# First block: part of the LRU output projection moved into the attention head loop, with attention values kept in one PSUM bank

A Trainium2 kernel in raw Bass, reviewed for correctness before it was run.

## The reference

~~~python
import math
import jax, jax.numpy as jnp
from jax import lax
import numpy as np
D_MODEL = 1024
BATCH = 1
SEQ = 512
DEPTH = 1
CHUNK = 64
MIX_WIDTH = D_MODEL
LRU_WIDTH = MIX_WIDTH // 2
ATT_WIDTH = MIX_WIDTH - LRU_WIDTH
LRU_BLOCKS = 8
LRU_BLOCK_W = LRU_WIDTH // LRU_BLOCKS
CONV_W = 4
LRU_C = 8.0
ATT_HEADS = 8
ATT_HEAD_DIM = ATT_WIDTH // ATT_HEADS
Q_BLOCK = 128
D_FF = -(-8 * D_MODEL // (3 * 256)) * 256
IN_COLS = 2 * LRU_WIDTH + 3 * ATT_WIDTH
EPS = 1e-6
def rms_norm(x, g):
    xf = x.astype(jnp.float32)
    xf = xf * lax.rsqrt(jnp.mean(xf * xf, axis=-1, keepdims=True) + EPS)
    return xf.astype(x.dtype) * g
def causal_depthwise_conv(x, w, b):
    s = x.shape[1]
    xp = jnp.pad(x, ((0, 0), (CONV_W - 1, 0), (0, 0)))
    y = b
    for i in range(CONV_W):
        y = y + xp[:, i:i + s, :] * w[i]
    return y
def block_diag_linear(x, w, b):
    bsz, s, _ = x.shape
    xb = x.reshape(bsz, s, LRU_BLOCKS, LRU_BLOCK_W)
    y = jnp.einsum('bsnc,ncd->bsnd', xb, w) + b
    return y.reshape(bsz, s, LRU_WIDTH)
def rg_lru(x, w_rg, b_rg, w_ig, b_ig, lam):
    r = jax.nn.sigmoid(block_diag_linear(x, w_rg, b_rg).astype(jnp.float32))
    i = jax.nn.sigmoid(block_diag_linear(x, w_ig, b_ig).astype(jnp.float32))
    log_a = -LRU_C * r * jax.nn.softplus(-lam.astype(jnp.float32))
    a = jnp.exp(log_a)
    mult = jnp.sqrt(-jnp.expm1(2.0 * log_a))
    bterm = mult * (i * x.astype(jnp.float32))
    def combine(e1, e2):
        a1, b1 = e1
        a2, b2 = e2
        return a1 * a2, a2 * b1 + b2
    _, h = lax.associative_scan(combine, (a, bterm), axis=1)
    return h.astype(x.dtype)
def stick_breaking_attention(q, k, v):
    bsz, s, h, dh = q.shape
    nb = s // Q_BLOCK
    scale = 1.0 / math.sqrt(dh)
    qb = q.reshape(bsz, nb, Q_BLOCK, h, dh).transpose(1, 0, 2, 3, 4)
    key_pos = jnp.arange(s)
    def one_block(args):
        q_blk, blk = args
        z = jnp.einsum('bqhd,bkhd->bhqk', q_blk, k).astype(jnp.float32) * scale
        t = blk * Q_BLOCK + jnp.arange(Q_BLOCK)
        mask = key_pos[None, :] < t[:, None]
        log_beta = jax.nn.log_sigmoid(z)
        log_1mb = jnp.where(mask, jax.nn.log_sigmoid(-z), 0.0)
        suffix = lax.cumsum(log_1mb, axis=3, reverse=True) - log_1mb
        att = jnp.where(mask, jnp.exp(log_beta + suffix), 0.0)
        return jnp.einsum('bhqk,bkhd->bqhd', att.astype(v.dtype), v)
    out = lax.map(one_block, (qb, jnp.arange(nb)))
    return out.transpose(1, 0, 2, 3, 4).reshape(bsz, s, h, dh)
def first_inputs(seed: int = 0) -> dict:
    key = jax.random.key(seed)
    ks = jax.random.split(key, 20)
    f32 = jnp.float32
    nrm = lambda k, shp, sc: jax.random.normal(k, shp, f32) * sc
    gain = lambda k, shp: 1.0 + 0.05 * jax.random.normal(k, shp, f32)
    x = jax.random.normal(ks[0], (BATCH, SEQ, D_MODEL), f32)
    u = jax.random.uniform(ks[9], (DEPTH, LRU_WIDTH), f32, 0.9, 0.999)
    a0 = u ** (1.0 / LRU_C)
    lru_lambda = jnp.log(a0) - jnp.log1p(-a0)
    return {
        "x": x,
        "norm_mix": gain(ks[1], (DEPTH, D_MODEL)),
        "w_in": nrm(ks[2], (DEPTH, D_MODEL, IN_COLS), D_MODEL ** -0.5),
        "conv_w": nrm(ks[3], (DEPTH, CONV_W, LRU_WIDTH), CONV_W ** -0.5),
        "conv_b": nrm(ks[4], (DEPTH, LRU_WIDTH), 0.01),
        "w_rg": nrm(ks[5], (DEPTH, LRU_BLOCKS, LRU_BLOCK_W, LRU_BLOCK_W), LRU_BLOCK_W ** -0.5),
        "b_rg": nrm(ks[6], (DEPTH, LRU_BLOCKS, LRU_BLOCK_W), 0.01),
        "w_ig": nrm(ks[7], (DEPTH, LRU_BLOCKS, LRU_BLOCK_W, LRU_BLOCK_W), LRU_BLOCK_W ** -0.5),
        "b_ig": nrm(ks[8], (DEPTH, LRU_BLOCKS, LRU_BLOCK_W), 0.01),
        "lru_lambda": lru_lambda,
        "norm_lru_out": gain(ks[10], (DEPTH, LRU_WIDTH)),
        "norm_att_out": gain(ks[11], (DEPTH, ATT_WIDTH)),
        "w_out": nrm(ks[12], (DEPTH, MIX_WIDTH, D_MODEL), MIX_WIDTH ** -0.5),
        "norm_ffn": gain(ks[13], (DEPTH, D_MODEL)),
        "w_ffn_in": nrm(ks[14], (DEPTH, D_MODEL, 2 * D_FF), D_MODEL ** -0.5),
        "w_ffn_out": nrm(ks[15], (DEPTH, D_FF, D_MODEL), D_FF ** -0.5),
        "norm_final": gain(ks[16], (D_MODEL,)),
    }
def first_block(x, norm_mix, w_in, conv_w, conv_b, w_rg, b_rg, w_ig, b_ig, lru_lambda,
              norm_lru_out, norm_att_out, w_out, norm_ffn, w_ffn_in, w_ffn_out, norm_final):
    bsz, s, _ = x.shape
    for l in range(DEPTH):
        h = rms_norm(x, norm_mix[l])
        u = jnp.einsum('bsd,de->bse', h, w_in[l])
        o = 0
        lru_x = u[..., o:o + LRU_WIDTH]; o += LRU_WIDTH
        lru_g = u[..., o:o + LRU_WIDTH]; o += LRU_WIDTH
        q = u[..., o:o + ATT_WIDTH].reshape(bsz, s, ATT_HEADS, ATT_HEAD_DIM); o += ATT_WIDTH
        k = u[..., o:o + ATT_WIDTH].reshape(bsz, s, ATT_HEADS, ATT_HEAD_DIM); o += ATT_WIDTH
        v = u[..., o:o + ATT_WIDTH].reshape(bsz, s, ATT_HEADS, ATT_HEAD_DIM)
        xc = causal_depthwise_conv(lru_x, conv_w[l], conv_b[l])
        hl = rg_lru(xc, w_rg[l], b_rg[l], w_ig[l], b_ig[l], lru_lambda[l])
        y_lru = jax.nn.gelu(lru_g) * hl
        y_att = stick_breaking_attention(q, k, v).reshape(bsz, s, ATT_WIDTH)
        y = jnp.concatenate([rms_norm(y_lru, norm_lru_out[l]),
                             rms_norm(y_att, norm_att_out[l])], axis=-1)
        x = x + jnp.einsum('bse,ed->bsd', y, w_out[l])
        h2 = rms_norm(x, norm_ffn[l])
        gu = jnp.einsum('bsd,df->bsf', h2, w_ffn_in[l])
        x = x + jnp.einsum('bsf,fd->bsd', jax.nn.silu(gu[..., :D_FF]) * gu[..., D_FF:], w_ffn_out[l])
    return rms_norm(x, norm_final)
CONV_WIDTH = D_MODEL // 2
CONV_GROUPS = 8
CONV_K = 3
ATTN_HEADS = 8
HEAD_DIM = 64
ATTN_WIDTH = ATTN_HEADS * HEAD_DIM
N_BRANCH = 2
FFN_HIDDEN = 2816
FFN_CONV_K = 3
IN_SPLITS = (CONV_WIDTH, CONV_WIDTH, CONV_WIDTH, ATTN_WIDTH, ATTN_WIDTH, ATTN_WIDTH, ATTN_HEADS, N_BRANCH * D_MODEL)
IN_WIDTH = sum(IN_SPLITS)
def rms_norm_2(x, g):
    x32 = x.astype(jnp.float32)
    y = x32 * lax.rsqrt(jnp.mean(x32 * x32, axis=-1, keepdims=True) + EPS)
    return y.astype(x.dtype) * g
def causal_dwconv(x, w):
    K = w.shape[0]
    S = x.shape[1]
    xp = jnp.pad(x, ((0, 0), (K - 1, 0), (0, 0)))
    y = xp[:, K - 1:K - 1 + S, :] * w[K - 1]
    for k in range(K - 1):
        y = y + xp[:, k:k + S, :] * w[k]
    return y
def forgetting_attention(q, k, v, log_f):
    B, S, H, hd = q.shape
    scale = 1.0 / np.sqrt(hd).astype(np.float32)
    F = jnp.cumsum(log_f, axis=1).transpose(0, 2, 1)
    qh = q.transpose(0, 2, 1, 3).astype(jnp.float32) * scale
    kh = k.transpose(0, 2, 1, 3).astype(jnp.float32)
    vh = v.transpose(0, 2, 1, 3).astype(jnp.float32)
    nb = S // Q_BLOCK
    q_blocks = qh.reshape(B, H, nb, Q_BLOCK, hd).transpose(2, 0, 1, 3, 4)
    fq_blocks = F.reshape(B, H, nb, Q_BLOCK).transpose(2, 0, 1, 3)
    k_pos = jnp.arange(S)
    def one_block(args):
        q_blk, fq_blk, i = args
        q_pos = i * Q_BLOCK + jnp.arange(Q_BLOCK)
        s = jnp.einsum('bhqd,bhkd->bhqk', q_blk, kh) + fq_blk[..., None] - F[:, :, None, :]
        s = jnp.where(k_pos[None, :] <= q_pos[:, None], s, -jnp.inf)
        p = jax.nn.softmax(s, axis=-1)
        return jnp.einsum('bhqk,bhkd->bhqd', p, vh)
    o = lax.map(one_block, (q_blocks, fq_blocks, jnp.arange(nb)))
    o = o.transpose(1, 0, 3, 2, 4).reshape(B, S, H * hd)
    return o.astype(q.dtype)
def second_inputs(seed: int = 0) -> dict:
    key = jax.random.key(seed)
    ks = jax.random.split(key, 16)
    f32 = jnp.float32
    L = DEPTH
    x = jax.random.normal(ks[0], (BATCH, SEQ, D_MODEL), f32)
    norm_mix_g = 1.0 + 0.02 * jax.random.normal(ks[1], (L, D_MODEL), f32)
    w_in = jax.random.normal(ks[2], (L, D_MODEL, IN_WIDTH), f32) * D_MODEL ** -0.5
    b_f = 2.0 + 0.5 * jax.random.normal(ks[3], (L, ATTN_HEADS), f32)
    b_gate = 0.02 * jax.random.normal(ks[4], (L, N_BRANCH * D_MODEL), f32)
    conv_mix_w = jax.random.normal(ks[5], (L, CONV_K, CONV_WIDTH), f32) * CONV_K ** -0.5
    w_out_conv = jax.random.normal(ks[6], (L, CONV_WIDTH, D_MODEL), f32) * CONV_WIDTH ** -0.5
    w_out_attn = jax.random.normal(ks[7], (L, ATTN_WIDTH, D_MODEL), f32) * ATTN_WIDTH ** -0.5
    w_o = jax.random.normal(ks[8], (L, D_MODEL, D_MODEL), f32) * D_MODEL ** -0.5
    norm_ffn_g = 1.0 + 0.02 * jax.random.normal(ks[9], (L, D_MODEL), f32)
    w_up = jax.random.normal(ks[10], (L, D_MODEL, 2 * FFN_HIDDEN), f32) * D_MODEL ** -0.5
    conv_ffn_w = jax.random.normal(ks[11], (L, FFN_CONV_K, 2 * FFN_HIDDEN), f32) * FFN_CONV_K ** -0.5
    w_down = jax.random.normal(ks[12], (L, FFN_HIDDEN, D_MODEL), f32) * FFN_HIDDEN ** -0.5
    norm_f_g = 1.0 + 0.02 * jax.random.normal(ks[13], (D_MODEL,), f32)
    return {"x": x, "norm_mix_g": norm_mix_g, "w_in": w_in, "b_f": b_f, "b_gate": b_gate,
            "conv_mix_w": conv_mix_w, "w_out_conv": w_out_conv, "w_out_attn": w_out_attn,
            "w_o": w_o, "norm_ffn_g": norm_ffn_g, "w_up": w_up, "conv_ffn_w": conv_ffn_w,
            "w_down": w_down, "norm_f_g": norm_f_g}
def second_block(x, norm_mix_g, w_in, b_f, b_gate, conv_mix_w, w_out_conv, w_out_attn,
              w_o, norm_ffn_g, w_up, conv_ffn_w, w_down, norm_f_g):
    B, S, _ = x.shape
    split_idx = list(np.cumsum(IN_SPLITS)[:-1])
    for l in range(DEPTH):
        h = rms_norm_2(x, norm_mix_g[l])
        proj = h @ w_in[l]
        cb, cc, cin, q, k, v, f_logit, g_logit = jnp.split(proj, split_idx, axis=-1)
        u = causal_dwconv(cc * cin, conv_mix_w[l])
        y_conv = (cb * u) @ w_out_conv[l]
        log_f = jax.nn.log_sigmoid((f_logit + b_f[l]).astype(jnp.float32))
        o = forgetting_attention(q.reshape(B, S, ATTN_HEADS, HEAD_DIM),
                                 k.reshape(B, S, ATTN_HEADS, HEAD_DIM),
                                 v.reshape(B, S, ATTN_HEADS, HEAD_DIM), log_f)
        y_attn = o @ w_out_attn[l]
        gates = jax.nn.sigmoid(g_logit + b_gate[l])
        g_conv, g_attn = jnp.split(gates, 2, axis=-1)
        x = x + (g_conv * y_conv + g_attn * y_attn) @ w_o[l]
        h = rms_norm_2(x, norm_ffn_g[l])
        up = causal_dwconv(h @ w_up[l], conv_ffn_w[l])
        a, b = jnp.split(up, 2, axis=-1)
        x = x + (jax.nn.silu(a) * b) @ w_down[l]
    return rms_norm_2(x, norm_f_g)
def setup_inputs(seed=0):
    out = dict(first_inputs(seed))
    for name, value in second_inputs(seed + 1).items():
        if name != "x":
            out[name + "_2"] = value
    return out
def reference(
    x, norm_mix, w_in, conv_w, conv_b, w_rg, b_rg, w_ig, b_ig, lru_lambda, norm_lru_out,
    norm_att_out, w_out, norm_ffn, w_ffn_in, w_ffn_out, norm_final, norm_mix_g_2, w_in_2, b_f_2,
    b_gate_2, conv_mix_w_2, w_out_conv_2, w_out_attn_2, w_o_2, norm_ffn_g_2, w_up_2,
    conv_ffn_w_2, w_down_2, norm_f_g_2,
):
    x = first_block(
        x, norm_mix, w_in, conv_w, conv_b, w_rg, b_rg, w_ig, b_ig, lru_lambda, norm_lru_out,
        norm_att_out, w_out, norm_ffn, w_ffn_in, w_ffn_out, norm_final,
    )
    return second_block(
        x, norm_mix_g_2, w_in_2, b_f_2, b_gate_2, conv_mix_w_2, w_out_conv_2, w_out_attn_2,
        w_o_2, norm_ffn_g_2, w_up_2, conv_ffn_w_2, w_down_2, norm_f_g_2,
    )
_drawn_inputs = setup_inputs
def setup_inputs(seed=0):
    import zlib
    import numpy as np
    out = dict(_drawn_inputs(seed))
    spreads = {}
    factors = {'b_rg': 8.0,
     'b_ig': 8.0,
     'norm_mix_g_2': 2.859,
     'b_gate_2': 8.0,
     'norm_ffn_g_2': 12.461,
     'norm_f_g_2': 7.704}
    for name, (base, spread) in spreads.items():
        noise = np.random.default_rng([zlib.crc32(name.encode()), seed]).standard_normal(out[name].shape)
        drawn = base * np.exp(spread * noise) if base else spread * noise
        out[name] = __import__('jax').numpy.asarray(drawn.astype(out[name].dtype))
    for name, factor in factors.items():
        out[name] = (out[name] * factor).astype(out[name].dtype)
    return out
~~~

## The kernel before

This version passed the check below.

Parts that the change does not touch are left out, as marked.

~~~python
from contextlib import ExitStack
import concourse.bass as bass
from concourse import mybir
F32 = mybir.dt.float32
F32R = mybir.dt.float32r
BF16 = mybir.dt.bfloat16
ALU = mybir.AluOpType
ACT = mybir.ActivationFunctionType
P = 128
TOKENS = 512
D = 1024
DC = D // P
TB = TOKENS // P
WIDTH = 512
WC = WIDTH // P
HEADS = 8
HD = WIDTH // HEADS
FF = 2816
FC = FF // P
EPS = 1e-6
SCALE = HD ** -0.5
MASKED = -1e30
SLAB = 2048
COLS_A = SLAB // DC
ROWS_B = SLAB // WIDTH
FFN_STEPS = FF // COLS_A
CAUSAL = sum(TOKENS - P * b for b in range(TB))
KEY_AT = [512, 128, 1024, 0]
QUERY_AT = [896, 1024, 512, 0]
QUERY_ORDER = [3, 2, 0, 1]
ROWS = [("norm_mix", 8), ("norm_ffn", 8), ("norm_final", 8), ("conv_w", 16), ("conv_b", 4), ("b_rg", 4),
        ("b_ig", 4), ("lru_lambda", 4), ("norm_lru_out", 4), ("norm_att_out", 4), ("norm_mix_g_2", 8),
        ("b_gate_2", 16), ("conv_mix_w_2", 12), ("norm_ffn_g_2", 8)]
AT = {}
_n = 0
FIRST_ROWS = ROWS[0][1]
for _name, _rows in ROWS:
    AT[_name] = _n
    _n += _rows
NROWS = _n
LRU_HEAD = 0
TAP_ROWS = 3 * 2 * FC // 2
SLABS = []
def _add(w, kind, k0, nk, c0, nc_):
    SLABS.append((w, kind, k0, nk, c0, nc_))
    return len(SLABS) - 1
def _cols_a(w, c0, n):
    first = len(SLABS)
    for j in range(n // COLS_A):
        _add(w, "A", 0, DC, c0 + j * COLS_A, COLS_A)
    return first
def _down(w):
    first = len(SLABS)
    for half in range(2):
        for k0 in range(0, FC, ROWS_B):
            _add(w, "B", k0, min(ROWS_B, FC - k0), half * WIDTH, WIDTH)
    return first
S_LX = _cols_a("w_in", 0, WIDTH)
S_LG = _cols_a("w_in", WIDTH, WIDTH)
S_Q = _cols_a("w_in", 2 * WIDTH, WIDTH)
S_K = _cols_a("w_in", 3 * WIDTH, WIDTH)
S_V = _add("w_in", "B", 0, ROWS_B, 4 * WIDTH, WIDTH)
_add("w_in", "B", ROWS_B, ROWS_B, 4 * WIDTH, WIDTH)
S_OUT_LRU = _add("w_out", "B", 0, WC, 0, WIDTH)
_add("w_out", "B", 0, WC, WIDTH, WIDTH)
S_OUT_ATT = _add("w_out", "B", WC, WC, 0, WIDTH)
_add("w_out", "B", WC, WC, WIDTH, WIDTH)
S_FFN = len(SLABS)
# ... lines 69 to 71 left out
S_DOWN = _down("w_ffn_out")
F_AT = 6 * WIDTH
# ... lines 74 to 78 left out
S_CC = _cols_a("w_in_2", WIDTH, WIDTH)
S_CIN = _cols_a("w_in_2", 2 * WIDTH, WIDTH)
S_CB = _cols_a("w_in_2", 0, WIDTH)
S_GC = _cols_a("w_in_2", F_AT + HEADS, D)
S_OC2 = _add("w_out_conv_2", "B", 0, WC, 0, WIDTH)
_add("w_out_conv_2", "B", 0, WC, WIDTH, WIDTH)
S_GA = _cols_a("w_in_2", F_AT + HEADS + D, D)
# ... lines 86 to 88 left out
S_UP = len(SLABS)
# ... lines 90 to 93 left out
N_SLABS = len(SLABS)
DOWN_SLABS = (N_SLABS - S_DOWN2) // 2
GROUP = []
_g = -1
for _s in range(N_SLABS):
    _inner = (_s in (S_V + 1, S_V2 + 1)
              or any(f <= _s < f + 2 * DOWN_SLABS and (_s - f) % DOWN_SLABS for f in (S_DOWN, S_DOWN2)))
    _g += not _inner
    GROUP.append(_g)
def src_count(q):
    return q + 1 - (WC if q >= C_M2 else 0)
def bank_of(g):
    return 4 * (g % 2)
def head_bank(h):
    return 5 - 3 * (h % 2)
def pair_bank(c):
    return c % 2
def _shares_count(g):
    s = GROUP.index(g)
    return s < S_LG or S_Q <= s < S_FFN or S_K2 <= s < S_GC or S_OC2 <= s < S_GA or S_OA2 <= s < S_O2
EVICTED_BEFORE = [sum(_shares_count(k) for k in range(g)) for g in range(GROUP[-1] + 1)]
def freed(g):
    s = GROUP.index(g)
    if S_LG <= s < S_Q:
        return "lg_ready", 2 * (s - S_LG + 1)
    if S_FFN <= s < S_DOWN:
        return ("ffn_up" if (s - S_FFN) % 2 else "ffn_gate"), 2 * ((s - S_FFN) // 2 + 1)
    if S_DOWN <= s < S_K2:
        return "src_ready", src_count(C_MIX2 + WC * ((s - S_DOWN) // DOWN_SLABS + 1) - 1)
    if S_GC <= s < S_OC2:
        return "gate_pre", 2 * (s - S_GC + 1)
    if S_GA <= s < S_OA2:
        return "gate_pre", DC + 2 * (s - S_GA + 1)
# ... lines 127 to 135 left out
SQ_FIRST = [0, 8, 12, 16, 24, 25, 40]
SQ_DONE = [8, 12, 16, 24, 39, 40, 48]
RSTD_AT = [0, 1, 2, 0, 1, 2, 0]
TURN = [0, 1, 2, 3, 5, 4, 6]
def two_blocks(nc, t, out):
    with ExitStack() as ctx:
        def sb(name, shape, dt=F32, where=None):
            return (where or ctx).enter_context(nc.sbuf_tensor(name, shape, dt))
        def sem(name):
            return ctx.enter_context(nc.semaphore(name))
# ... lines 146 to 230 left out
        psum = ctx.enter_context(nc.psum_tensor("psum", [P, 8, TOKENS], F32))
# ... lines 232 to 242 left out
        x_turned = sem("x_turned")
        w_hi_ready, w_lo_ready = sem("w_hi_ready"), sem("w_lo_ready")
        slab_done = sem("slab_done")
        evicted = sem("evicted")
        src_ready = sem("src_ready")
        act_hi_ready, act_lo_ready = sem("act_hi_ready"), sem("act_lo_ready")
        sq_ready, sq_summed = sem("sq_ready"), sem("sq_summed")
        ssq_done, root_done, rstd_ready = sem("ssq_done"), sem("root_done"), sem("rstd_ready")
        dve_step = sem("dve_step")
        act_step = sem("act_step")
        conv_done, gates_done, gate_read, tanh_done = sem("conv_done"), sem("gates_done"), sem("gate_read"), sem("tanh_done")
        root_t_done, gelu_done = sem("root_t_done"), sem("gelu_done")
        row_turned = sem("row_turned")
        lg_ready = sem("lg_ready")
        lru_scaled = sem("lru_scaled")
        z_done, z_abs, z_log, soft_ready = sem("z_done"), sem("z_abs"), sem("z_log"), sem("soft_ready")
        soft_hi_ready, soft_lo_ready = sem("soft_hi_ready"), sem("soft_lo_ready")
        suffix_done, att_ready, pv_done = sem("suffix_done"), sem("att_ready"), sem("pv_done")
        ffn_gate, ffn_silu = sem("ffn_gate"), sem("ffn_silu")
        ffn_up, ffn_hidden = sem("ffn_up"), sem("ffn_hidden")
        hid_hi_ready, hid_lo_ready = sem("hid_hi_ready"), sem("hid_lo_ready")
        xn_sq, xn_mean = sem("xn_sq"), sem("xn_mean")
        f_abs = sem("f_abs")
        ms2_ready, f_pre, f_exp, f_ln, f_sum = sem("ms2_ready"), sem("f_pre"), sem("f_exp"), sem("f_ln"), sem("f_sum")
        negf_done, negf_ready = sem("negf_done"), sem("negf_ready")
        gate_pre, gate_ready = sem("gate_pre"), sem("gate_ready")
        s_done, s_max, p_exp, p_ready2, pt_done, pt_ready = sem("s_done"), sem("s_max"), sem("p_exp"), sem("p_ready2"), sem("pt_done"), sem("pt_ready")
        pv2_done = sem("pv2_done")
        up_scaled, up_tap, up_conv, up_silu = sem("up_scaled"), sem("up_tap"), sem("up_conv"), sem("up_silu")
        up_mid = sem("up_mid")
        up_hidden, up_hi, up_lo = sem("up_hidden"), sem("up_hi"), sem("up_lo")
        rows_done, xn_gained, xn_scaled = sem("rows_done"), sem("xn_gained"), sem("xn_scaled")
        xn_inverse = sem("xn_inverse")
        xn_turned, xn_ready, xn_sum, xn_root, xn_out, stored = sem("xn_turned"), sem("xn_ready"), sem("xn_sum"), sem("xn_root"), sem("xn_out"), sem("stored")
        def col(name, j, n=P):
            return par[0:n, AT[name] + j:AT[name] + j + 1]
        def tap_col(tap, chunk):
# ... lines 280 to 380 left out
        def _(act):
            A = nc.scalar.activation
# ... lines 383 to 392 left out
            def square(src, scale=1.0):
# ... lines 394 to 397 left out
                state["sq"] += 1
            def split_act(q, hi, src, gain, free=None):
                act.wait_ge(src_ready, src_count(q))
                if free is not None:
                    act.wait_ge(slab_done, free)
                A(hi, src, ACT.Copy, scale=gain).then_inc(act_hi_ready, 1)
            def root(r, src):
                act.wait_ge(ssq_done, r + 1)
                A(rstd[:, RSTD_AT[r]], src, ACT.Sqrt, bias=eps[:, 0:1],
                  scale=1.0 / (WIDTH if r in (N_LRU, N_ATT) else D)).then_inc(root_done, 1)
            act.dma_start(first_rows[:, :], t[ROWS[0][0]][0].rearrange("(r c) -> r c", c=P)).then_inc(first_in, 16)
            act.wait_ge(par_done, 1)
# ... lines 410 to 423 left out
            for s in range(0, S_V + 1):
# ... lines 425 to 429 left out
                if 2 <= s < 2 + WC:
# ... lines 431 to 433 left out
                    if c >= 2:
                        act.wait_ge(src_ready, C_LRU + c - 1)
                    A(gate_t[:, c % 2], psum[:, b + 2], ACT.Sigmoid, bias=col("b_rg", c)).then_inc(act_step, 1)
                    A(gate_i[:, c % 2], psum[:, b + 3], ACT.Sigmoid, bias=col("b_ig", c)).then_inc(gate_read, 1)
                    act.wait_ge(act_step, c + 1)
                    if c == 0:
# ... lines 440 to 443 left out
                if 4 <= s < 4 + WC:
                    act.wait_ge(src_ready, C_LRU + s - 3)
                    square(lx[:, s - 4])
            root(N_LRU, psum[:, 4])
# ... lines 448 to 457 left out
            def att_operand(c):
                act.wait_ge(src_ready, C_ATT + c + 1)
                square(yatt[:, c])
                split_act(C_ATT + c, act_hi[:, WC + c], yatt[:, c], col("norm_att_out", c), S_V + 2)
            def weights(h):
                act.wait_ge(suffix_done, h + 1)
                if h >= 2:
                    act.wait_ge(pv_done, h - 1)
                b = head_bank(h)
                A(att[:, h % 2], psum[:, b:b + 3].rearrange("p b n -> p (b n)")[:, 0:CAUSAL], ACT.Exp).then_inc(att_ready, 1)
            log_part(0)
            split_w(S_V + 3)
            weights(0)
            for h in range(HEADS):
# ... lines 472 to 475 left out
                if LRU_HEAD <= h < LRU_HEAD + WC:
                    c = h - LRU_HEAD
                    act.wait_ge(lru_scaled, c + 1)
                    split_act(C_LRU + c, act_hi[:, c], lx[:, c], col("norm_lru_out", c), S_V + 2)
                if h >= 3 and h % 2:
# ... lines 481 to 519 left out
            for s in range(S_K2, S_OA2 - 1):
# ... lines 521 to 533 left out
                if S_GC <= s < S_OC2 or S_GA <= s < S_OA2 - 1:
                    for j in range(2):
                        m = n_gate % DC
                        dst = gc[:, m] if n_gate < DC else ga[:, m]
                        act.wait_ge(gate_pre, n_gate + 1)
                        A(dst, tmp[:, n_gate % 4], ACT.Sigmoid, bias=col("b_gate_2", n_gate)).then_inc(gate_ready, 1)
                        n_gate += 1
                if s in (S_CB, S_CB + 1):
# ... lines 542 to 551 left out
            for h in range(HEADS):
                act.wait_ge(pt_done, h + 1)
                if h >= 2:
                    act.wait_ge(pv2_done, h - 1)
                b = head_bank(h)
                A(probs_T[:, h % 2], psum[:, b:b + 3].rearrange("p b n -> p (b n)")[:, 0:CAUSAL], ACT.Copy).then_inc(pt_ready, 1)
                if h + 1 < HEADS:
                    exps(h + 1)
                if h >= 2 and h % 2 == 0:
                    c = (h - 2) // 2
                    act.wait_ge(pv2_done, 2 * c + 2)
                    A(act_hi[:, WC + c], psum[:, pair_bank(c)], ACT.Copy).then_inc(act_hi_ready, 1)
            act.wait_ge(pv2_done, HEADS)
            A(act_hi[:, DC - 1], psum[:, pair_bank(WC - 1)], ACT.Copy).then_inc(act_hi_ready, 1)
            act.wait_ge(gate_pre, 2 * DC)
            for m in (DC - 2, DC - 1):
                A(ga[:, m], ga[:, m], ACT.Sigmoid, bias=col("b_gate_2", DC + m)).then_inc(gate_ready, 1)
            for s in range(S_OA2, S_UP):
                split_w(s + 2)
# ... lines 571 to 620 left out
        def _(dve):
            V = nc.vector
# ... lines 623 to 634 left out
            def split_w(s, i=None):
# ... lines 636 to 640 left out
                V.tensor_tensor(w_lo[:, s % 2, 0:n], raw[:, s % 2, 0:n], w_hi[:, s % 2, 0:n].bitcast(F32),
                                ALU.subtract).then_inc(w_lo_ready, 1)
            def split_act(q, hi, lo, src, gain=None):
                dve.wait_ge(act_hi_ready, q + 1)
                if gain is None:
                    ins = V.tensor_tensor(lo, src, hi.bitcast(F32), ALU.subtract)
                else:
                    ins = V.scalar_tensor_tensor(lo, src, gain, hi.bitcast(F32), ALU.mult, ALU.subtract)
                ins.then_inc(act_lo_ready, 1)
            def finished(s, i=None):
                dve.wait_ge(slab_done, s + 1 + (0 if i is None else 2 * i))
            def bank(s, m):
                return psum[:, bank_of(GROUP[s]) + m]
            def inverse(r):
# ... lines 655 to 661 left out
            for c in range(DC):
                dve.wait_ge(x_turned, c + 1)
                V.tensor_copy(xT[:, c], psum[:, c]).then_inc(src_ready, 1)
                if c == 0:
                    dve.wait_ge(par_ready, 1)
# ... lines 667 to 670 left out
            def decay_rate():
# ... lines 672 to 691 left out
                settle()
                V.scalar_tensor_tensor(decay[:, :], small[:, 20:24], 8.0, small[:, 24:28], ALU.mult, ALU.add).then_inc(decay_ready, 1)
            def conv(c):
                mark(V.tensor_scalar(xc[:, c], lx[:, c], col("conv_w", 3 * WC + c), col("conv_b", c), ALU.mult, ALU.add))
# ... lines 696 to 703 left out
            def lru(c):
# ... lines 705 to 719 left out
                dve.wait_ge(gelu_done, c + 1)
                V.tensor_tensor(lx[:, c], lru_rc[:, :], lg[:, c], ALU.mult).then_inc(src_ready, 1)
                dve.wait_ge(src_ready, C_LRU + c + 1)
            inverse(N_MIX)
            for s in range(S_LX, S_V):
# ... lines 725 to 753 left out
                b = head_bank(h)
                return psum[:, b:b + 3].rearrange("p b n -> p (b n)")[:, 0:CAUSAL]
            def log_part(h):
                dve.wait_ge(z_log, h + 1)
                if h >= 2:
                    dve.wait_ge(suffix_done, h - 1)
                V.scalar_tensor_tensor(soft[:, h % 2], head_columns(h), 0.0, stick[:, h % 2],
                                       ALU.max, ALU.add).then_inc(soft_ready, 1)
                dve.wait_ge(soft_ready, h + 1)
                V.tensor_copy(soft_hi[:, h % 2, P:], soft[:, h % 2, P:]).then_inc(soft_hi_ready, 1)
                dve.wait_ge(soft_hi_ready, h + 1)
                V.tensor_tensor(soft_lo[:, h % 2, P:], soft[:, h % 2, P:], soft_hi[:, h % 2, P:].bitcast(F32),
                                ALU.subtract).then_inc(soft_lo_ready, 1)
            def att_out(c):
                dve.wait_ge(pv_done, 2 * c + 2)
                V.tensor_copy(yatt[:, c], psum[:, pair_bank(c)]).then_inc(src_ready, 1)
            inverse(N_LRU)
            log_part(0)
            finished(S_V + 1)
            for b in range(TB):
                ins = V.tensor_scalar(v[:, b], bank(S_V + 1, b), small[:, 32 + b:33 + b], None, ALU.mult)
            free(ins)
            split_w(S_V + 3)
            for h in range(HEADS):
                if h + 1 < HEADS:
                    log_part(h + 1)
                if LRU_HEAD <= h < LRU_HEAD + WC:
                    c = h - LRU_HEAD
                    V.tensor_tensor(lx[:, c], lx[:, c], R(N_LRU), ALU.mult).then_inc(lru_scaled, 1)
                    dve.wait_ge(lru_scaled, c + 1)
                if h >= 2 and h % 2 == 0:
                    att_out((h - 2) // 2)
                if LRU_HEAD <= h < LRU_HEAD + WC:
                    split_act(C_LRU + c, act_hi[:, c], act_lo[:, c], lx[:, c], col("norm_lru_out", c))
                if h >= 3 and h % 2:
                    c = (h - 3) // 2
                    split_act(C_ATT + c, act_hi[:, WC + c], act_lo[:, WC + c], yatt[:, c], col("norm_att_out", c))
            att_out(WC - 1)
            split_act(C_ATT + WC - 1, act_hi[:, DC - 1], act_lo[:, DC - 1], yatt[:, WC - 1], col("norm_att_out", WC - 1))
            for s in (S_OUT_LRU, S_OUT_LRU + 1):
                finished(s)
                for m in range(4):
                    c = 4 * (s % 2) + m
                    ins = V.tensor_tensor(xT[:, c], bank(s, m), xT[:, c], ALU.add)
                    mark(ins) if m < 3 else free(ins)
                split_w(s + 2)
            inverse(N_ATT)
            settle()
            for s in (S_OUT_ATT, S_OUT_ATT + 1):
                finished(s)
                for m in range(4):
                    c = 4 * (s % 2) + m
                    ins = V.tensor_tensor(tmp[:, m % 2], bank(s, m), R(N_ATT), ALU.mult)
                    mark(ins) if m < 3 else free(ins)
                    settle()
                    V.tensor_tensor(xT[:, c], xT[:, c], tmp[:, m % 2], ALU.add).then_inc(src_ready, 1)
                    dve.wait_ge(src_ready, src_count(C_FFN + c))
                    if m:
                        split_act(C_FFN + c - 1, act_hi[:, c - 1], act_lo[:, c - 1], xT[:, c - 1], col("norm_ffn", c - 1))
                split_act(C_FFN + c, act_hi[:, c], act_lo[:, c], xT[:, c], col("norm_ffn", c))
                split_w(s + 2)
            inverse(N_FFN)
            with dve.Fori(0, FFN_STEPS) as i:
                finished(S_FFN, i)
                for j in range(2):
                    V.tensor_tensor(tmp[:, j], bank(S_FFN, j), R(N_FFN), ALU.mult).then_inc(ffn_gate, 1)
                split_w(S_FFN + 2, i)
                finished(S_FFN + 1, i)
                for j in range(2):
                    V.tensor_tensor(tmp[:, 4 + j], bank(S_FFN + 1, j), R(N_FFN), ALU.mult).then_inc(ffn_up, 1)
                for j in range(2):
                    dve.wait_ge(ffn_up, 2 * i + (j + 1))
# ... lines 826 to 836 left out
            for s in range(S_DOWN, S_K2):
# ... lines 838 to 843 left out
                for m in range(4):
                    c = 4 * half + m
                    V.tensor_tensor(xT[:, c], bank(s, m), xT[:, c], ALU.add).then_inc(src_ready, 1)
                    dve.wait_ge(src_ready, src_count(C_MIX2 + c))
                    if m:
                        split_act(C_MIX2 + c - 1, act_hi[:, c - 1], act_lo[:, c - 1], xT[:, c - 1], gain_both[:, c - 1:c])
# ... lines 850 to 853 left out
            settle()
            V.tensor_tensor(R(N_MIX2), bank(S_K2, 3), R(N_MIX2), ALU.add).then_inc(ms2_ready, 1)
            inverse(N_MIX2)
            both = R(N_MIX2)
            n_gate = 0
            for s in range(S_K2, S_OA2 - 1):
                finished(s)
                c0 = (s - S_K2) % 2 * 2 if s < S_V2 else (s - S_CC) % 2 * 2
                if s == S_F2:
                    free(V.tensor_tensor(fsum[:, 0], psum[0:HEADS, bank_of(GROUP[s])], rstd[0:HEADS, RSTD_AT[N_MIX2]], ALU.mult))
                    settle()
                    V.tensor_scalar(fsum[:, 0], fsum[:, 0], f_bias[:, 0:1], None, ALU.add).then_inc(f_pre, 1)
                elif s < S_V2:
                    for j in range(2):
# ... lines 868 to 888 left out
                elif s < S_OC2 or s >= S_GA:
                    for j in range(2):
                        if n_gate >= 4:
                            dve.wait_ge(gate_ready, n_gate - 3)
                        V.tensor_tensor(tmp[:, n_gate % 4], bank(s, j), both, ALU.mult).then_inc(gate_pre, 1)
                        n_gate += 1
                else:
# ... lines 896 to 929 left out
                if S_CB <= s < S_GC:
                    settle()
                    for j in range(2):
                        c = c0 + j
                        V.tensor_tensor(conv_u[:, c], conv_u[:, c], tmp[:, 4 + j], ALU.mult).then_inc(src_ready, 1)
                    dve.wait_ge(src_ready, src_count(C_Z2 + c0 + 1))
                if S_CB < s <= S_CB + 2:
                    for c in range(2 * (s - S_CB - 1), 2 * (s - S_CB)):
# ... lines 938 to 961 left out
            for j in range(2):
                V.tensor_tensor(ga[:, DC - 2 + j], bank(S_OA2 - 1, j), both, ALU.mult).then_inc(gate_pre, 1)
            split_w(S_OA2 + 1)
            for h in range(HEADS):
# ... lines 966 to 972 left out
            for s in range(S_OA2, S_O2):
# ... lines 974 to 976 left out
                for m in range(4):
# ... lines 978 to 980 left out
                    settle()
                    V.tensor_tensor(gc[:, c], gc[:, c], tmp[:, m], ALU.add).then_inc(src_ready, 1)
                    dve.wait_ge(src_ready, src_count(C_M2 + c))
                    if m:
                        split_act(C_M2 + c - 1, m_hi[:, c - 1], m_lo[:, c - 1], gc[:, c - 1])
                split_act(C_M2 + c, m_hi[:, c], m_lo[:, c], gc[:, c])
                split_w(s + 2)
            for s in range(S_O2, S_UP):
                finished(s)
                for j in range(2):
                    c = 2 * (s - S_O2) + j
                    V.tensor_tensor(xT[:, c], bank(s, j), xT[:, c], ALU.add).then_inc(src_ready, 1)
                split_w(s + 2)
                dve.wait_ge(src_ready, src_count(C_UP2 + c))
                for c in (c - 1, c):
                    split_act(C_UP2 + c, act_hi[:, c], act_lo[:, c], xT[:, c], col("norm_ffn_g_2", c))
            inverse(N_FFN2)
            with dve.Fori(0, FFN_STEPS) as i:
                for side in range(2):
                    own, to = (0, 2) if side == 0 else (4, 0)
                    finished(S_UP + side, i)
                    for j in range(2):
                        V.tensor_tensor(tmp[:, own + j], bank(S_UP + side, j), R(N_FFN2), ALU.mult).then_inc(up_scaled, 1)
                    if side == 0:
                        split_w(S_UP + 2, i)
                    for j in range(2):
                        dve.wait_ge(up_scaled, 4 * i + (2 * side + j + 1))
                        dve.wait_ge(up_tap, 4 * i + (2 * side + j + 1))
                        V.scalar_tensor_tensor(tmp[:, to + j, 1:], tmp[:, own + j, 0:TOKENS - 1],
                                               tap_col(1, 2 * i + (side * FC + j)), tmp[:, to + j, 1:],
                                               ALU.mult, ALU.add).then_inc(up_mid, 1)
                    for j in range(2):
                        dve.wait_ge(up_mid, 4 * i + (2 * side + j + 1))
                        V.scalar_tensor_tensor(tmp[:, to + j, 2:], tmp[:, own + j, 0:TOKENS - 2],
                                               tap_col(0, 2 * i + (side * FC + j)), tmp[:, to + j, 2:],
                                               ALU.mult, ALU.add).then_inc(up_conv, 1)
                for j in range(2):
                    dve.wait_ge(up_conv, 4 * i + (j + 3))
# ... lines 1019 to 1029 left out
            def add_rows(s, n):
                b, half = n % TB, n // TB
                part = xnat[:, b, half * WIDTH:(half + 1) * WIDTH]
                V.tensor_tensor(part, bank(s, b), part, ALU.add).then_inc(xn_sum, 1)
            for s in range(S_DOWN2, N_SLABS - 2):
                finished(s)
# ... lines 1036 to 1051 left out
            for n in range(TB + 2):
# ... lines 1053 to 1055 left out
                if 0 <= n - 1 < TB:
                    b = n - 1
                    dve.wait_ge(xn_sq, TB + b + 1)
                    V.tensor_tensor(small[:, 48 + b:49 + b], small[:, 8 + b:9 + b], small[:, 8 + TB + b:9 + TB + b], ALU.add).then_inc(xn_mean, 1)
                if n >= 2:
                    b = n - 2
# ... lines 1062 to 1069 left out
        def _(pe):
# ... lines 1071 to 1081 left out
            def wait_w(s, i=None):
                pe.wait_ge(w_lo_ready, s + 1 + (0 if i is None else 2 * i))
            def product(dst, stationary, moving, first, last):
                mm(dst, stationary[0], moving[0], start=first, stop=False)
                mm(dst, stationary[0], moving[1], start=False, stop=False)
                return mm(dst, stationary[1], moving[0], start=False, stop=last)
            def w_part(s, k, c0, n):
                at = k * SLABS[s][5] + c0
                return w_hi[:, s % 2, at:at + n], w_lo[:, s % 2, at:at + n]
            def act_part(chunk, t0=0, n=TOKENS):
                return act_hi[:, chunk, t0:t0 + n], act_lo[:, chunk, t0:t0 + n]
            def slab_a(s, q=None, i=None, part=act_part):
                wait_w(s, i)
                b = bank_of(GROUP[s])
                for k in range(DC):
                    if q is not None:
                        pe.wait_ge(act_lo_ready, q + k + 1)
                    for j in range(SLABS[s][5] // P):
                        ins = product(psum[:, b + j], w_part(s, k, j * P, P), part(k), k == 0, k == DC - 1)
                ins.then_inc(slab_done, 1)
            def slab_b(s, part, q=None, order=(0, 1, 2, 3), before_last=None):
                wait_w(s)
                wait_banks(GROUP[s])
                b = bank_of(GROUP[s])
                if q is not None:
                    pe.wait_ge(act_lo_ready, q + WC)
                for m in order:
                    if m == order[-1] and before_last is not None:
# ... lines 1110 to 1113 left out
            def slab_v(s, part):
# ... lines 1115 to 1122 left out
                ins.then_inc(slab_done, 1)
            def sum_squares(r, bank):
                pe.wait_ge(sq_summed, SQ_DONE[r])
                mm(psum[:, bank], ones[:], acc[:, r % 2], start=True, stop=True).then_inc(ssq_done, 1)
            def turn_row(row, bank):
                for tb in range(TB):
                    ins = mm(psum[:, bank, tb:tb + 1], row[:, tb * P:(tb + 1) * P], ident[:, 0:1],
# ... lines 1130 to 1144 left out
            for s in range(S_V):
                if s == 0:
                    pe.wait_ge(src_ready, 2)
                    pe.wait_ge(const_bf, 5)
                if s == S_Q:
# ... lines 1150 to 1161 left out
                if 2 <= s < 2 + WC:
                    c = s - 2
                    if c == 0:
                        pe.wait_ge(bd_in, 64)
                    if c >= 2:
                        pe.wait_ge(gate_read, c - 1)
                    pe.wait_ge(conv_done, c + 1)
                    b = bank_of(GROUP[s])
                    mm(psum[:, b + 2], gate_bd[:, 0, c], xc[:, c], start=True, stop=True)
                    mm(psum[:, b + 3], gate_bd[:, 1, c], xc[:, c], start=True, stop=True).then_inc(gates_done, 1)
            def columns(h, at, n):
                return psum[:, head_bank(h) + at // TOKENS, at % TOKENS:at % TOKENS + n]
            def head_rows(x, h, t0, n):
                p = HD * (h % 2)
                return x[p:p + HD, h // 2, t0:t0 + n]
            def values(h, weights, v_rows):
                p = HD * (h % 2)
                for kb in range(TB):
                    n = TOKENS - kb * P
                    ins = mm(psum[p:p + HD, pair_bank(h // 2), kb * P:TOKENS], v_rows[:, kb, h * HD:(h + 1) * HD],
                             weights[:, h % 2, KEY_AT[kb]:KEY_AT[kb] + n], start=kb == 0, stop=kb == TB - 1,
                             skip_group_check=True)
                return ins
            def scores_kq(h):
                if h >= 2:
                    pe.wait_ge(att_ready, h - 1)
                for kb in (0, 1, 3, 2):
                    n = TOKENS - kb * P
                    dst = columns(h, KEY_AT[kb], n)
                    mm(dst, head_rows(kT, h, kb * P, P), head_rows(qT, h, kb * P, n), start=kb != 3, stop=False,
                       skip_group_check=True)
                    ins = mm(dst[:, 0:P], ident_bf[:], mask_kq[:], start=False, stop=True, skip_group_check=True)
                ins.then_inc(z_done, 1)
            def suffix(h):
                pairs = [(kb, jb) for kb in (0, 1, 3, 2) for jb in range(kb, TB)]
                def part(kb, jb, source, kind):
                    n = TOKENS - jb * P
                    weights = neg_tri if jb == kb else neg_ones
                    return mm(columns(h, KEY_AT[kb] + (jb - kb) * P, n), weights[:].bitcast(F32) if kind == F32 else weights[:],
                              source[:, h % 2, KEY_AT[jb]:KEY_AT[jb] + n], start=False, stop=True, skip_group_check=True)
                pe.wait_ge(soft_ready, h + 1)
                for kb, jb in pairs:
                    if jb == TB - 1:
                        part(kb, jb, soft, F32)
                for source, ready in ((soft_hi, soft_hi_ready), (soft_lo, soft_lo_ready)):
                    pe.wait_ge(ready, h + 1)
                    for kb, jb in pairs:
                        if jb < TB - 1:
                            ins = part(kb, jb, source, F32R)
                ins.then_inc(suffix_done, 1)
            def values_kq(h):
                pe.wait_ge(att_ready, h + 1)
                if h >= 4 and h % 2 == 0:
                    pe.wait_ge(src_ready, C_ATT + h // 2 - 1)
                values(h, att, v).then_inc(pv_done, 1)
            pe.wait_ge(gate_read, WC)
            turn_row(rstd[:, 0], 7)
            slab_v(S_V, 0)
            wait_freed(GROUP[S_V] - 1)
            sum_squares(N_LRU, 4)
            pe.wait_ge(row_read, 1)
            scores_kq(0)
            slab_v(S_V + 1, 1)
            suffix(0)
            wait_freed(GROUP[S_V])
            pe.wait_ge(root_done, N_LRU + 1)
            scores_kq(1)
            for h in range(1, HEADS):
                if h + 1 < HEADS:
                    scores_kq(h + 1)
                if h == 1:
                    values_kq(h - 1)
                suffix(h)
                if h > 1:
                    values_kq(h - 1)
            pe.wait_ge(att_ready, HEADS)
            values_kq(HEADS - 1)
            slab_b(S_OUT_LRU, act_part, q=C_LRU)
            pe.wait_ge(src_ready, C_ATT + WC)
            sum_squares(N_ATT, 0)
            slab_b(S_OUT_LRU + 1, act_part, order=(1, 2, 3, 0), before_last=lambda: pe.wait_ge(root_done, N_ATT + 1))
            slab_b(S_OUT_ATT, lambda k: act_part(WC + k), q=C_ATT)
            slab_b(S_OUT_ATT + 1, lambda k: act_part(WC + k))
            def up_and_down(s0, s_down, q, r, transposed, hid0, between):
                wait_banks(GROUP[s0])
                slab_a(s0, q=q)
                sum_squares(r, bank_of(GROUP[s0]) + 3)
                wait_banks(GROUP[s0 + 1])
                slab_a(s0 + 1)
                with pe.Fori(1, FFN_STEPS) as i:
                    for j in range(2):
                        name, _ = freed(GROUP[s0 + j])
                        per = freed(GROUP[s0 + 2 + j])[1] - freed(GROUP[s0 + j])[1]
                        pe.wait_ge(sems[name], i * per + (freed(GROUP[s0 + j])[1] - per))
                        slab_a(s0 + j, i=i)
                for s in range(s_down, s_down + 2 * DOWN_SLABS):
# ... lines 1258 to 1284 left out
            for s in list(range(S_K2, S_V2)) + list(range(S_CC, S_OA2 - 1)):
# ... lines 1286 to 1302 left out
                if S_CC <= s < S_CC + HEADS:
# ... lines 1304 to 1307 left out
                    if h >= 2:
                        pe.wait_ge(negf_ready, h - 1)
                    mm(psum[:, bank_of(GROUP[s]) + 3], ident[0:HEADS, h:h + 1].broadcast_to([HEADS, P]), fsum[:, 0], start=True, stop=True).then_inc(negf_done, 1)
            def scores_qk(h):
                if h >= 2:
# ... lines 1313 to 1318 left out
                    ins = mm(dst[:, i * P:n], ident_bf[:], mask_qk[:], start=False, stop=True, skip_group_check=True)
                    if i != 2:
                        ins.then_inc(s_done, 1)
            def turn_probs(h):
                pe.wait_ge(s_max, TB * (h + 1))
                for n, i in enumerate(QUERY_ORDER):
                    pe.wait_ge(p_ready2, TB * h + n + 1)
                    for kb in range(i + 1):
                        ins = nc.tensor.transpose(columns(h, KEY_AT[kb] + (i - kb) * P, P),
                                                  probs[:, h % 2, QUERY_AT[i] + kb * P:QUERY_AT[i] + (kb + 1) * P], ident[:])
                ins.then_inc(pt_done, 1)
            def values_qk(h):
                pe.wait_ge(pt_ready, h + 1)
                if h >= 4 and h % 2 == 0:
                    pe.wait_ge(act_lo_ready, C_O2 + h // 2 - 1)
                values(h, probs_T, v2).then_inc(pv2_done, 1)
            s = S_OA2 - 1
            wait_w(s)
            wait_banks(GROUP[s])
            for j in range(2):
                for k in range(DC):
                    if j == 0 and k == WC:
                        wait_freed(GROUP[s - 1])
                        scores_qk(0)
                    ins = product(psum[:, bank_of(GROUP[s]) + j], w_part(s, k, j * P, P), act_part(k), k == 0, k == DC - 1)
            ins.then_inc(slab_done, 1)
            turn_probs(0)
            scores_qk(1)
            def branch_part(m):
                if m == 1:
                    wait_w(S_OA2)
                    pe.wait_ge(act_lo_ready, C_O2 + WC - 1)
                for k in range(WC - 1):
                    product(psum[:, bank_of(GROUP[S_OA2]) + m], w_part(S_OA2, k, m * P, P), act_part(WC + k), k == 0, False)
# ... lines 1353 to 1365 left out
            branch_part(3)
            pe.wait_ge(act_lo_ready, C_O2 + WC)
            for m in (1, 2, 3, 0):
                for k in range(WC - 1 if m else 0, WC):
# ... lines 1370 to 1390 left out
NAMES = ["x", "norm_mix", "w_in", "conv_w", "conv_b", "w_rg", "b_rg", "w_ig", "b_ig", "lru_lambda", "norm_lru_out",
# ... lines 1392 to 1394 left out
def kernel(**inputs):
# ... lines 1396 to 1400 left out
    for name in NAMES:
        a = np.ascontiguousarray(inputs[name])
        arrays[f"in_{name}"] = a
        tensors[name] = nc.dram_tensor(f"in_{name}", a.shape, mybir.dt.from_np(a.dtype), kind="ExternalInput").ap()
    out = nc.dram_tensor("out", (1, TOKENS, D), F32, kind="ExternalOutput").ap()
# ... lines 1406 to 1409 left out
~~~

## The change

During the stick-breaking head loop, TensorE starts the LRU half of the output projection early. Two of the four output chunks of `S_OUT_LRU` are computed in half-contractions at heads 3 to 6. To free PSUM bank 1 for them, all attention value products go to bank 0 and wait for each pair's `att_out` before reuse. VectorE scales all four LRU chunks before the loop, does each low-part split one head later, and adds each early result into `xT` under the new `early_done` and `early_read` semaphores.

~~~diff
--- before.py
+++ after.py
@@ -38,8 +38,9 @@
     AT[_name] = _n
     _n += _rows
 NROWS = _n
 LRU_HEAD = 0
+EARLY, EARLY_HEAD = 2, 3
 TAP_ROWS = 3 * 2 * FC // 2
 SLABS = []
 def _add(w, kind, k0, nk, c0, nc_):
     SLABS.append((w, kind, k0, nk, c0, nc_))
@@ -107,8 +108,10 @@
 def head_bank(h):
     return 5 - 3 * (h % 2)
 def pair_bank(c):
     return c % 2
+def early_part(h):
+    return ((h - EARLY_HEAD) // 2, 2 * ((h - EARLY_HEAD) % 2)) if EARLY_HEAD <= h < EARLY_HEAD + 2 * EARLY else None
 def _shares_count(g):
     s = GROUP.index(g)
     return s < S_LG or S_Q <= s < S_FFN or S_K2 <= s < S_GC or S_OC2 <= s < S_GA or S_OA2 <= s < S_O2
 EVICTED_BEFORE = [sum(_shares_count(k) for k in range(g)) for g in range(GROUP[-1] + 1)]
@@ -254,8 +257,9 @@
         root_t_done, gelu_done = sem("root_t_done"), sem("gelu_done")
         row_turned = sem("row_turned")
         lg_ready = sem("lg_ready")
         lru_scaled = sem("lru_scaled")
+        early_done, early_read = sem("early_done"), sem("early_read")
         z_done, z_abs, z_log, soft_ready = sem("z_done"), sem("z_abs"), sem("z_log"), sem("soft_ready")
         soft_hi_ready, soft_lo_ready = sem("soft_hi_ready"), sem("soft_lo_ready")
         suffix_done, att_ready, pv_done = sem("suffix_done"), sem("att_ready"), sem("pv_done")
         ffn_gate, ffn_silu = sem("ffn_gate"), sem("ffn_silu")
@@ -765,41 +769,46 @@
                 V.tensor_tensor(soft_lo[:, h % 2, P:], soft[:, h % 2, P:], soft_hi[:, h % 2, P:].bitcast(F32),
                                 ALU.subtract).then_inc(soft_lo_ready, 1)
             def att_out(c):
                 dve.wait_ge(pv_done, 2 * c + 2)
-                V.tensor_copy(yatt[:, c], psum[:, pair_bank(c)]).then_inc(src_ready, 1)
+                V.tensor_copy(yatt[:, c], psum[:, 0]).then_inc(src_ready, 1)
             inverse(N_LRU)
             log_part(0)
             finished(S_V + 1)
             for b in range(TB):
                 ins = V.tensor_scalar(v[:, b], bank(S_V + 1, b), small[:, 32 + b:33 + b], None, ALU.mult)
             free(ins)
             split_w(S_V + 3)
+            for c in range(WC):
+                V.tensor_tensor(lx[:, c], lx[:, c], R(N_LRU), ALU.mult).then_inc(lru_scaled, 1)
+            dve.wait_ge(lru_scaled, WC)
             for h in range(HEADS):
+                if LRU_HEAD < h <= LRU_HEAD + WC:
+                    c = h - LRU_HEAD - 1
+                    split_act(C_LRU + c, act_hi[:, c], act_lo[:, c], lx[:, c], col("norm_lru_out", c))
+                if h > EARLY_HEAD and early_part(h - 1) and early_part(h - 1)[1]:
+                    m = early_part(h - 1)[0]
+                    dve.wait_ge(early_done, m + 1)
+                    V.tensor_tensor(xT[:, m], psum[:, 1], xT[:, m], ALU.add).then_inc(early_read, 1)
                 if h + 1 < HEADS:
                     log_part(h + 1)
-                if LRU_HEAD <= h < LRU_HEAD + WC:
-                    c = h - LRU_HEAD
-                    V.tensor_tensor(lx[:, c], lx[:, c], R(N_LRU), ALU.mult).then_inc(lru_scaled, 1)
-                    dve.wait_ge(lru_scaled, c + 1)
                 if h >= 2 and h % 2 == 0:
                     att_out((h - 2) // 2)
-                if LRU_HEAD <= h < LRU_HEAD + WC:
-                    split_act(C_LRU + c, act_hi[:, c], act_lo[:, c], lx[:, c], col("norm_lru_out", c))
                 if h >= 3 and h % 2:
                     c = (h - 3) // 2
                     split_act(C_ATT + c, act_hi[:, WC + c], act_lo[:, WC + c], yatt[:, c], col("norm_att_out", c))
             att_out(WC - 1)
             split_act(C_ATT + WC - 1, act_hi[:, DC - 1], act_lo[:, DC - 1], yatt[:, WC - 1], col("norm_att_out", WC - 1))
             for s in (S_OUT_LRU, S_OUT_LRU + 1):
                 finished(s)
-                for m in range(4):
+                for m in range(EARLY if s == S_OUT_LRU else 0, 4):
                     c = 4 * (s % 2) + m
                     ins = V.tensor_tensor(xT[:, c], bank(s, m), xT[:, c], ALU.add)
                     mark(ins) if m < 3 else free(ins)
                 split_w(s + 2)
             inverse(N_ATT)
             settle()
+            dve.wait_ge(early_read, EARLY)
             for s in (S_OUT_ATT, S_OUT_ATT + 1):
                 finished(s)
                 for m in range(4):
                     c = 4 * (s % 2) + m
@@ -1173,13 +1182,13 @@
                 return psum[:, head_bank(h) + at // TOKENS, at % TOKENS:at % TOKENS + n]
             def head_rows(x, h, t0, n):
                 p = HD * (h % 2)
                 return x[p:p + HD, h // 2, t0:t0 + n]
-            def values(h, weights, v_rows):
+            def values(h, weights, v_rows, bank):
                 p = HD * (h % 2)
                 for kb in range(TB):
                     n = TOKENS - kb * P
-                    ins = mm(psum[p:p + HD, pair_bank(h // 2), kb * P:TOKENS], v_rows[:, kb, h * HD:(h + 1) * HD],
+                    ins = mm(psum[p:p + HD, bank, kb * P:TOKENS], v_rows[:, kb, h * HD:(h + 1) * HD],
                              weights[:, h % 2, KEY_AT[kb]:KEY_AT[kb] + n], start=kb == 0, stop=kb == TB - 1,
                              skip_group_check=True)
                 return ins
             def scores_kq(h):
@@ -1210,11 +1219,11 @@
                             ins = part(kb, jb, source, F32R)
                 ins.then_inc(suffix_done, 1)
             def values_kq(h):
                 pe.wait_ge(att_ready, h + 1)
-                if h >= 4 and h % 2 == 0:
-                    pe.wait_ge(src_ready, C_ATT + h // 2 - 1)
-                values(h, att, v).then_inc(pv_done, 1)
+                if h >= 2 and h % 2 == 0:
+                    pe.wait_ge(src_ready, C_ATT + h // 2)
+                values(h, att, v, 0).then_inc(pv_done, 1)
             pe.wait_ge(gate_read, WC)
             turn_row(rstd[:, 0], 7)
             slab_v(S_V, 0)
             wait_freed(GROUP[S_V] - 1)
@@ -1233,13 +1242,25 @@
                     values_kq(h - 1)
                 suffix(h)
                 if h > 1:
                     values_kq(h - 1)
+                if early_part(h):
+                    m, k0 = early_part(h)
+                    if h == EARLY_HEAD:
+                        wait_w(S_OUT_LRU)
+                    if k0 == 0 and m:
+                        pe.wait_ge(early_read, m)
+                    pe.wait_ge(act_lo_ready, C_LRU + (WC if m else k0 + 2))
+                    for k in (k0, k0 + 1):
+                        ins = product(psum[:, 1], w_part(S_OUT_LRU, k, m * P, P), act_part(k), k == 0, k == WC - 1)
+                    if k0:
+                        ins.then_inc(early_done, 1)
             pe.wait_ge(att_ready, HEADS)
             values_kq(HEADS - 1)
-            slab_b(S_OUT_LRU, act_part, q=C_LRU)
+            slab_b(S_OUT_LRU, act_part, q=C_LRU, order=range(EARLY, 4))
             pe.wait_ge(src_ready, C_ATT + WC)
             sum_squares(N_ATT, 0)
+            pe.wait_ge(early_read, EARLY)
             slab_b(S_OUT_LRU + 1, act_part, order=(1, 2, 3, 0), before_last=lambda: pe.wait_ge(root_done, N_ATT + 1))
             slab_b(S_OUT_ATT, lambda k: act_part(WC + k), q=C_ATT)
             slab_b(S_OUT_ATT + 1, lambda k: act_part(WC + k))
             def up_and_down(s0, s_down, q, r, transposed, hid0, between):
@@ -1330,9 +1351,9 @@
             def values_qk(h):
                 pe.wait_ge(pt_ready, h + 1)
                 if h >= 4 and h % 2 == 0:
                     pe.wait_ge(act_lo_ready, C_O2 + h // 2 - 1)
-                values(h, probs_T, v2).then_inc(pv2_done, 1)
+                values(h, probs_T, v2, pair_bank(h // 2)).then_inc(pv2_done, 1)
             s = S_OA2 - 1
             wait_w(s)
             wait_banks(GROUP[s])
             for j in range(2):
~~~

## The check

The check is the build for the chip, then a run in the instruction-level simulator with its race detector on. The run must end, and the outputs must be finite and agree with the reference within bounds. The ways it can end:

A. it passes
B. a data race: two accesses to the same memory (SBUF, PSUM or DRAM) that nothing orders, a PSUM bank conflict among them
C. a semaphore race: a wait that different increments can meet, or an increment or clear that is not ordered with a wait and can change what the wait sees
D. deadlock or hang: instructions wait on each other for ever, whether the build finds the cycle, the simulator stops, or the run times out
E. NaN or inf turns up in an output or on the way
F. wrong values: finite, but they differ from the reference by more than the check allows
G. a read of memory that was never written or still holds another tile's data, or an access out of bounds
H. the build refuses the kernel: no space, an operand or instruction that the hardware rules do not allow, or a check of the builder such as low-precision accumulation
I. the chip stops the program with an error

## The review, before the run

**Order of `act_lo_ready` increments (riskiest).** This semaphore is one counter, raised by VectorE once per `split_act`. Here `C_LRU` is 8 and `C_ATT` is 12, in line with `SQ_FIRST`.

Before the change, VectorE split LRU chunk c at head c. Head 3 therefore did LRU 3 and then attention 0, and the count followed the chunk index.

Now `if LRU_HEAD < h <= LRU_HEAD + WC: c = h - LRU_HEAD - 1` puts LRU 0 to 3 at heads 1 to 4. The attention split still runs at `h >= 3 and h % 2`, so attention 0 comes at the end of head 3. The counts become:
- 9: LRU 0
- 10: LRU 1
- 11: LRU 2
- 12: attention 0
- 13: LRU 3

TensorE at h = 4 has `early_part(4) = (0, 2)` and runs `pe.wait_ge(act_lo_ready, C_LRU + (WC if m else k0 + 2))`, which is a wait for 12. It then multiplies k = 2 and 3, and `act_part(3)` reads `act_lo[:, 3]`. The increment that meets 12 is attention 0. The write of `act_lo[:, 3]` is the next VectorE instruction and raises the count to 13.

Does anything else order the two?
- `scores_kq(5)` and `values_kq(3)` wait on ScalarE's `att_ready`.
- `suffix(4)` waits on `log_part(4)`, which VectorE does at head 3, before both splits.
- The `early_read` wait is skipped for m = 0.
- The `act_hi_ready` chain covers only the high part: ScalarE still does LRU 3 before attention 0.

So the VectorE write and the TensorE read of `act_lo[:, 3]` are unordered. They are probably close in time too, since VectorE starts the LRU 3 split just as TensorE is released.

**Other early waits.** m = 0, k0 = 0 waits for 10, which is LRU 0 and 1, so it is safe. m = 1 also waits for 12, but `early_read >= 1` comes from VectorE at head 5, after LRU 3, so it is safe. The later `slab_b(S_OUT_LRU, ...)` is covered by the same wait.

**Bank 0.** `values_kq(2c)` waits for `src_ready >= C_ATT + c`, which is `att_out(c - 1)`. `att_out(c)` waits for `pv_done >= 2c + 2`. `sum_squares(N_ATT, 0)` follows `src_ready >= C_ATT + WC`. Safe.

**Bank 1.** The V eviction from banks 0 to 3 is covered by `wait_freed(GROUP[S_V])` before `scores_kq(1)`. m = 1 waits for `early_read` 1, and `S_OUT_LRU + 1`, which uses banks 0 to 3, waits for `early_read` 2. Safe. The accumulation stays open over heads 3–4 and 5–6, but no other start touches bank 1 meanwhile.

**Weights.** S_OUT_LRU is slab 10, slot 0. `wait_w(S_OUT_LRU)` precedes the first use. Slab 12 replaces it only after slab 10's `slab_done`, which TensorE issues after all early products.

**Late part of S_OUT_LRU.** Group 9 uses banks 4 to 7, and `order=range(EARLY, 4)` writes banks 6 and 7. VectorE evicts the same m = 2 and 3, and `free` still fires at m = 3.

**xT and lx.** Chunks 0 and 1 are added once each, and `dve.wait_ge(early_read, EARLY)` precedes their next update. `lx` is scaled under `lru_scaled`, with a wait for all four before VectorE reads them.

**Deadlock.** VectorE head 5 waits for TensorE's head 4 early part, which needs only attention 0 from VectorE head 3. VectorE head 7 waits for TensorE head 6, which needs `log_part(6)` from VectorE head 5. `values_kq(4)` needs `att_out(1)` at VectorE head 4, which needs `values_kq(3)`. No cycle.

**Numerics.** The same products are summed in the same way; only the time of the addition moves.

**Least trusted place:** the wait for `C_LRU + WC` at h = 4, where a count stands in for a chunk that is no longer the twelfth to be split.

A 8%, B 82%, C 3%, D 2%, E 1%, F 2%, G 1%, H 1%, I 0%

Forecast: B.

## The result

The version failed with a data race.

~~~text
RaceCondition: Single-core race (core 0)
READ(act_lo) without proper synchronization with prior op WRITE(act_lo) which is DVE instruction #141, but this READ is only synchronized with DVE instructions through #140.
Prior Instruction I-1671 : DVE TensorScalarPtr wait:S[act_hi_ready]>=12 out=[dt.float32r@act_lo_set+1536:[[4096, 128], [1, 512]]] in=[dt.float32@lx_set+1536:[[2048, 128], [1, 512]], dt.float32@par_set+59:[[240, 128], [1, 1]], dt.float32@act_hi_set+1536:[[4096, 128], [1, 512]]] op0=AluOpType.mult reverse0=False op1=AluOpType.subtract reverse1=False apply_transpose=False is_tensor_scalar_addr=False is_scalar_tensor_tensor=True is_tensor_tensor_scan=False negate_second_output=False  update:S[act_lo_ready]++1
Current Instruction I-3486 :  PE Matmult out=[dt.float32@psum_set+512:[[4096, 128], [1, 512]]] in=[dt.float32r@act_lo_set+1536:[[4096, 128], [1, 512]], dt.float32r@w_hi_set+1536:[[4096, 128], [1, 128]]] start_tensor_calc=False stop_tensor_calc=False tile_size=(128, 128) tile_position=(0, 0) 
~~~

## The repair

A later version passed the same check. Against the failing version:

~~~diff
--- before.py
+++ after.py
@@ -787,22 +787,24 @@
                     split_act(C_LRU + c, act_hi[:, c], act_lo[:, c], lx[:, c], col("norm_lru_out", c))
                 if h > EARLY_HEAD and early_part(h - 1) and early_part(h - 1)[1]:
                     m = early_part(h - 1)[0]
                     dve.wait_ge(early_done, m + 1)
                     V.tensor_tensor(xT[:, m], psum[:, 1], xT[:, m], ALU.add).then_inc(early_read, 1)
                 if h + 1 < HEADS:
                     log_part(h + 1)
                 if h >= 2 and h % 2 == 0:
                     att_out((h - 2) // 2)
-                if h >= 3 and h % 2:
-                    c = (h - 3) // 2
+                if h >= 4 and h % 2 == 0:
+                    c = (h - 4) // 2
                     split_act(C_ATT + c, act_hi[:, WC + c], act_lo[:, WC + c], yatt[:, c], col("norm_att_out", c))
             att_out(WC - 1)
+            c = WC - 2
+            split_act(C_ATT + c, act_hi[:, WC + c], act_lo[:, WC + c], yatt[:, c], col("norm_att_out", c))
             split_act(C_ATT + WC - 1, act_hi[:, DC - 1], act_lo[:, DC - 1], yatt[:, WC - 1], col("norm_att_out", WC - 1))
             for s in (S_OUT_LRU, S_OUT_LRU + 1):
                 finished(s)
                 for m in range(EARLY if s == S_OUT_LRU else 0, 4):
                     c = 4 * (s % 2) + m
                     ins = V.tensor_tensor(xT[:, c], bank(s, m), xT[:, c], ALU.add)
                     mark(ins) if m < 3 else free(ins)
                 split_w(s + 2)
             inverse(N_ATT)
~~~

## Why

**Fault.** `act_lo_ready` is one counter, raised by every `split_act` on VectorE. A wait for q + 1 on it stands for chunk q because the splits are meant to be done in the order of their `q` numbers. The change broke that order for one pair.

Before the change, VectorE split LRU chunk c in trip h = c. Trip 3 then did LRU 3 before the attention 0 split that ends the trip. The change moved the LRU splits one head later:

`if LRU_HEAD < h <= LRU_HEAD + WC:` with `c = h - LRU_HEAD - 1`

LRU 3 now falls at the top of trip 4. The attention split stayed at `if h >= 3 and h % 2:`, so attention 0 still ends trip 3. With `C_LRU` = 8, the counter runs as follows:
- LRU 0, 1 and 2 bring it to 9, 10 and 11.
- Attention 0 brings it to 12.
- LRU 3 brings it to 13.

On TensorE, `early_part(4)` is (0, 2). The wait `pe.wait_ge(act_lo_ready, C_LRU + (WC if m else k0 + 2))` asks for 8 + 4 = 12. Attention 0 meets it, and the products for k = 2 and 3 follow. The second product of k = 3 reads `act_lo[:, 3]`, which LRU 3 has yet to write.

**The message.** The read is at `act_lo_set+1536`, and 3 · 512 makes that chunk 3. The weights are at `w_hi_set+1536`, that is k · 512 + m · 128 with k = 3 and m = 0. The output, `psum_set+512`, is bank 1. This is the early product of m = 0 at h = 4.

The earlier write is a `TensorScalarPtr` waiting for `act_hi_ready` >= 12. That is q + 1 with q = 11, which is LRU 3 and confirms `C_LRU` = 8. It is DVE instruction #141, and the read is ordered only through #140. By the code, the instruction just before LRU 3's split is attention 0's split, whose increment meets the wait.

Nothing printed gives TensorE another order. `suffix(4)` waits for `log_part(4)`, which VectorE does in trip 3, before both splits. The `early_read` wait is skipped for m = 0. For m = 1 it is taken, and the increment it needs comes from VectorE's trip 5, after LRU 3.

**Repair.** Attention c is now split in trip 2c + 4: `if h >= 4 and h % 2 == 0:` with `c = (h - 4) // 2`. In trip 4, LRU 3 comes at the top and attention 0 at the end. The count of 12 is LRU 3 again, 13 is attention 0, and the old wait means what it says. This cures the race by restoring the order and does not merely silence the check.

The two lines after `att_out(WC - 1)` that set `c = WC - 2` and split it are the other half of the move. The loop now reaches only attention 0 and 1, so attention 2 must be split after it, before attention 3. Without them one split and one increment would be missing. No line of the repair is unrelated.

Raising the early wait for m = 0, k0 = 2 to 13 would also have put the read after LRU 3 in the failing version's order (not run).

**Not settled.** The message proves missing order. It does not say whether the simulated read found old bytes, or by how much the output would have been off.

## On a chip

Yes, it could do harm: TensorE may read `act_lo[:, 3]` before or while VectorE writes it, and the product would take an old low part, probably a finite one left from the first projection, into `xT[:, 0]`, and nothing in the code would report it. That engines run in parallel and are ordered only by semaphores is stated on the Trainium skill's page "Trainium Architecture — The Big Picture"; the rest follows from the code. How often it would happen and how large the error would be is not shown.

## The review in hindsight

The review named the fault and the letter. The deciding step was writing out `act_lo_ready` value by value in VectorE's new program order, instead of trusting that `C_LRU + WC` means LRU chunk 3. That list put attention 0 at 12 and LRU 3 at 13. The review then asked what else could order the read and closed `att_ready`, `suffix(4)`, `early_read` and the `act_hi_ready` chain one by one. It also separated m = 0 from m = 1, which has the same wait but is saved by `early_read`. The message agrees on the chunk, the operand and the write being the VectorE instruction just after the last one the read is ordered with; it does not print that last one.

Its remark that the two accesses are "probably close in time too" was a guess that no run shows, but the forecast did not depend on it.

## What to carry to other kernels

When several kinds of work raise one counting semaphore, a number in a wait stands for an item by the order in which the producer does the items, and can stand for another item when that order changes. If a change moves one kind of work by a loop trip, write out the counter in the producer's new program order, and compare every wait with the item that its reader touches. Check each wait for each trip: another semaphore may cover one trip and not the next.
